# A change to a kernel

A Trainium2 kernel in Tile for eight cores. Each change is traced through the code before it is run; then its result is given, and at the end why.

## The inputs

From the reference program:

~~~python
D_MODEL = 1024
BATCH = 1
SEQ = 512
DEPTH = 1
CTX_LEN = 256
GRID_W = 64
CHUNK = 128
ROWS_PER_CHUNK = CHUNK // GRID_W
EPS = 1e-6
SSD_HEAD_DIM = 64
SSD_HEADS = D_MODEL // SSD_HEAD_DIM
SSD_WIDTH = SSD_HEADS * SSD_HEAD_DIM
SSD_GROUPS = 4
SSD_STATE = 128
SSD_CONV = 3
DT_MIN = 0.001
DT_MAX = 0.1
GN = SSD_GROUPS * SSD_STATE
N_XBC = SSD_WIDTH + 2 * GN
N_SCAN = N_XBC + 2 * SSD_HEADS
MLP_WIDTH = D_MODEL
MLP_GROUP_DIM = 128
MLP_GROUPS = MLP_WIDTH // MLP_GROUP_DIM
N_IN = N_SCAN + SSD_WIDTH + 2 * MLP_WIDTH + 2 * D_MODEL
N_EXPERTS = 16
EXPERT_FF = D_MODEL
CAPACITY_FACTOR = 2
kernel_name = 'hybrid_ssd_gmlp_ecmoe_dit_prefix'
_first_inputs = setup_float32
_narrow_inputs = setup_float32
~~~

The reference program's inputs, by name, type and shape, before any split over the cores:

~~~text
x: bfloat16 [1, 512, 1024]
c: bfloat16 [1, 1024]
ctx: bfloat16 [1, 256, 1024]
c_ctx: bfloat16 [1024]
ada_w: bfloat16 [1, 1024, 6144]
ada_b: bfloat16 [1, 6144]
norm1_w: bfloat16 [1, 1024]
norm2_w: bfloat16 [1, 1024]
w_in: bfloat16 [1, 1024, 7200]
conv_w: bfloat16 [1, 3, 2048]
conv_b: bfloat16 [1, 2048]
dt_bias: bfloat16 [1, 2, 16]
a_log: bfloat16 [1, 2, 16]
d_skip: bfloat16 [1, 16]
ssd_norm_w: bfloat16 [1, 1024]
sgu_ln_w: bfloat16 [1, 1024]
sgu_ln_b: bfloat16 [1, 1024]
w_s: bfloat16 [1, 8, 128, 128]
b_s: bfloat16 [1, 8, 128]
w_pa: bfloat16 [1, 1024, 1024]
w_pb: bfloat16 [1, 1024, 1024]
w_o: bfloat16 [1, 1024, 1024]
router_w: bfloat16 [1, 1024, 16]
w_gate: bfloat16 [1, 16, 1024, 1024]
w_up: bfloat16 [1, 16, 1024, 1024]
w_down: bfloat16 [1, 16, 1024, 1024]
final_norm_w: bfloat16 [1024]
~~~

## The kernel

This version passes the check below. Parts that the changes do not touch are left out, as marked.

~~~python
from concourse import mybir
import concourse.bass as bass
from concourse.libnrt import PhysicalAddress, get_dma_mask_from_physical, logical_to_physical_core_id
from concourse.masks import make_identity
BF = mybir.dt.bfloat16
F32 = mybir.dt.float32
I32 = mybir.dt.int32
ACT = mybir.ActivationFunctionType
ALU = mybir.AluOpType
G8 = [list(range(8))]
CORES = ("core_a", "core_b", "hbm")
EPS = 1e-6
def input_shard_spec():
    return {
        "w_s": (None, CORES, None, None),
        "b_s": (None, CORES, None),
        "sgu_ln_w": (None, CORES),
        "sgu_ln_b": (None, CORES),
        "dt_bias": (None, None, CORES),
        "a_log": (None, None, CORES),
        "d_skip": (None, CORES),
        "w_gate": (None, CORES, None, None),
# ... lines 23 to 25 left out
def kernel(tc, ins, outs):
    nc = tc.nc
    V, S, T, GP, SY = nc.vector, nc.scalar, nc.tensor, nc.gpsimd, nc.sync
# ... lines 29 to 31 left out
    with es:
        cp = es.enter_context(tc.sbuf_pool(name="cp", bufs=1))
        op = es.enter_context(tc.sbuf_pool(name="op", bufs=1))
        pp = es.enter_context(tc.psum_pool(name="pp", bufs=8))
        def sb(name, shape, dt=BF):
            return cp.tile(shape, dt, name=name)
        def ov(name, shape, dt, off):
            return op.tile(shape, dt, name=name, offset=off)
        lim = {"r0": [12288, 36864], "r0z": [0, 12288], "r2": [65536, 98304], "r1b": [36864, 65536], "r4": [98304, 114688], "r0b": [32768, 36864], "r5": [114688, 131072]}
        def rg_(name, shape, dt=BF, reg="r2"):
            n = 4 if dt in (F32, I32) else 2
            for d in shape[1:]:
                n *= d
            n = (n + 31) // 32 * 32
            o = lim[reg][0]
            lim[reg][0] += n
            assert lim[reg][0] <= lim[reg][1], (name, lim[reg])
            return op.tile(shape, dt, name=name, offset=o)
        def ps(name, dt=F32):
            return pp.tile([128, 512] if dt == F32 else [128, 1024], dt, name=name, tag="b")
        dep = mybir.DependencyInfo(mybir.DependencyClass.Sync, mybir.DependencyReason.DATA)
        queued = []
        def wload(dst, src, after=None, depth=4):
            i = SY.dma_start(out=dst, in_=src)
            if after is not None:
                tc.add_manual_dep(i.ins, after.ins.name, dep, reason="paced load")
            if len(queued) >= depth:
                tc.add_manual_dep(i.ins, queued[-depth].ins.name, dep, reason="paced load")
            queued.append(i)
            return i
        ET = mybir.EngineType
        es.enter_context(tc.manual_schedule(engines={ET.PE, ET.Activation, ET.DVE, ET.Pool, ET.SP}))
        def exchange(dst, src, pattern, kind="repeat"):
            with tc.collective(replica_groups=G8, shared_outs=[dst], sems=1) as cc:
                (recv,) = cc.sems
                inc = cc.remote_dma_broadcast_einops(dst, src, remote_sem=recv, **{kind: pattern})
                cc.wait_inc(recv, inc, acquire=[dst])
        def rsqrt(o, i, scale):
            S.activation(o, i, ACT.Ln, scale=scale, bias=epst[:])
            S.activation(o, o, ACT.Exp, scale=-0.5)
        crow = sb("crow", [24, 128])
        vrow = sb("vrow", [12, 128])
        vrow2 = sb("vrow2", [24, 128])
        S.dma_start(out=crow[0:8, :], in_=ins["c"][0, :].rearrange("(k p) -> k p", p=128))
        S.dma_start(out=crow[8:16, :], in_=ins["c_ctx"][:].rearrange("(k p) -> k p", p=128))
        S.dma_start(out=crow[16:24, :], in_=ins["norm1_w"][0, :].rearrange("(k p) -> k p", p=128))
# ... lines 78 to 93 left out
        lnw = rg_("lnw", [1, 128])
        lnb = rg_("lnb", [128, 128])
        wsr = rg_("wsr", [128, 128])
        bsr = rg_("bsr", [1, 128])
        SY.dma_start(out=wsr[:], in_=ins["w_s"][0, 0])
        SY.dma_start(out=lnb[:], in_=ins["sgu_ln_b"][0, :].partition_broadcast(128))
        ident = sb("ident", [128, 128])
        make_identity(nc, ident[:])
        onesb = sb("onesb", [128, 128])
# ... lines 103 to 105 left out
        mhalf = sb("mhalf", [128, 1], F32)
        V.memset(mhalf[:], -0.5)
        epst = sb("epst", [128, 1], F32)
        V.memset(epst[:], EPS)
        def warm(n, pw=None):
            pw = pw or ps("pw")
            for _ in range(n):
                T.matmul(pw[:].rearrange("p (c i) -> p c i", c=4), onesb[:], ident[:].unsqueeze(1).to_broadcast([128, 4, 128]), start=True, stop=True)
        tri = sb("tri", [128, 4, 128], F32)
        for q, (cm, st, base) in enumerate([(-1, 1, 0), (1, -1, 0), (1, -1, -1), (-1, 1, -1)]):
# ... lines 116 to 126 left out
        GP.dma_start(out=dtb[:], in_=ins["dt_bias"][0].partition_broadcast(128))
        alog = sb("alog", [128, 2, 2])
        GP.dma_start(out=alog[:], in_=ins["a_log"][0].partition_broadcast(128))
# ... lines 130 to 136 left out
        def xstat(c):
            src = xt[c][:] if c < 4 else ct[c - 4][:]
            if c % 2 == 0:
                S.activation(junk[:], src, ACT.Square, accum_out=ssx[:, c:c + 1])
            else:
                V.scalar_tensor_tensor(junk2[:], src, 1.0, src, op0=ALU.mult, op1=ALU.mult, accum_out=ssx[:, c:c + 1])
        def xrs(c0, n=2):
            rsqrt(rsx[:, c0:c0 + n], ssx[:, c0:c0 + n], 1.0 / 1024)
        def xnorm(c0, n=2):
            for c in range(c0, c0 + n):
                if c < 4:
                    V.tensor_scalar_mul(dxh[:, c, :], ident[:], rsx[:, c:c + 1])
                    V.scalar_tensor_tensor(dxl[:, c, :], ident[:], rsx[:, c:c + 1], dxh[:, c, :], op0=ALU.mult, op1=ALU.subtract)
                else:
                    V.tensor_scalar_mul(xr[:, c - 4, :], ct[c - 4][:], rsx[:, c:c + 1])
# ... lines 152 to 173 left out
        def xtrans(c, ks):
            for k in ks:
                for q in range(2):
                    T.matmul(pxl[k][:, c * 128:c * 128 + 128], xt[c][:, k * 128:k * 128 + 128], (dxh, dxl)[q][:, c, :], start=(q == 0), stop=(q == 1))
# ... lines 178 to 203 left out
        wgab = ov("wgab", [128, 8, 256], BF, 36864 + 5 * 2048)
# ... lines 205 to 207 left out
        WXS, WB, WC, WV, WU, WZ = range(6)
# ... lines 209 to 213 left out
        for q in (WC, WZ, WV):
            wload(win[q][:], winv[:, :, bass.ds(offs[q], 128)])
        SY.dma_start(out=adab[:, 256:768], in_=ins["ada_b"][0:1, bass.ds(pid * 512 + 2048, 512)])
        for q in range(4):
            wload(ada2[:, q * 2:q * 2 + 2, :], adav[:, q * 2:q * 2 + 2, bass.ds(pid * 512 + 2048, 512)])
        wload(win[WU][:], winv[:, :, bass.ds(offs[WU], 128)])
        for q in range(2):
            wload(wgab[:, q * 4:q * 4 + 4, :], winv[:, q * 4:q * 4 + 4, bass.ds(pid * 256 + 5152, 256)])
        xown = sb("xown", [64, 1024])
        rwb = sb("rwb", [128, 8, 16])
        SY.dma_start(out=xown[:], in_=ins["x"][0, bass.ds(pid * 64, 64), :])
        SY.dma_start(out=rwb[:], in_=ins["router_w"][0].rearrange("(k p) n -> p k n", p=128))
        wpb = ov("wpb", [128, 8, 1024], BF, 98304)
        wpa = ov("wpa", [128, 8, 1024], BF, 114688)
        wo = ov("wo", [128, 8, 1024], BF, 131072)
        wg, wu, wd = [None] * 2, [None] * 2, [None] * 2
        wg[0], wu[0] = sb("wg0", [128, 8, 1024]), sb("wu0", [128, 8, 1024])
        def bigload(t, src):
            v = src.rearrange("(k p) n -> p k n", p=128)
            for k in range(8):
                wload(t[:, k, :], v[:, k, :])
        bigload(wpb, ins["w_pb"][0])
        bigload(wpa, ins["w_pa"][0])
        bigload(wo, ins["w_o"][0])
        bigload(wg[0], ins["w_gate"][0, 0])
        bigload(wu[0], ins["w_up"][0, 0])
        xstat(4)
        xstat(5)
        xrs(4)
# ... lines 243 to 247 left out
        pl0 = ps("pl0")
        vT2 = sb("vT2", [128, 24], F32)
        n2, nws, nwf = vT2[:, 0:8], vT2[:, 8:16], vT2[:, 16:24]
        dcol = vT[:, 20:21]
        diag = rg_("diag", [128, 9, 128])
        s1 = sb("s1", [128, 2, 8], F32)
        for l in range(2):
            V.scalar_tensor_tensor(s1[:, l, :], modv[:, 8:16, l], 1.0, n1, op0=ALU.add, op1=ALU.mult)
        xmL = [ov(f"xmL{k}", [128, 512], BF, 53248 + k * 1024) for k in range(8)]
        xmC = [ov(f"xmC{k}", [128, 256], BF, 61440 + k * 512) for k in range(8)]
        def xs_mm(k):
            T.matmul(pl0[:], win[WXS][:, k, :], xmL[k][:], start=(k == 0), stop=(k == 7))
# ... lines 260 to 274 left out
        negm = sb("negm", [128, 2, 128])
# ... lines 276 to 291 left out
        GP.dma_start(out=vrow2[0:8, :], in_=ins["norm2_w"][0, :].rearrange("(k p) -> k p", p=128))
        GP.dma_start(out=vrow2[8:16, :], in_=ins["ssd_norm_w"][0, :].rearrange("(k p) -> k p", p=128))
        GP.dma_start(out=vrow2[16:24, :], in_=ins["final_norm_w"][:].rearrange("(k p) -> k p", p=128))
        GP.dma_start(out=lnw[:], in_=ins["sgu_ln_w"][0:1, :])
        GP.dma_start(out=bsr[:], in_=ins["b_s"][0, 0:1, :])
# ... lines 297 to 300 left out
        xnorm(4)
        def inproj(w, name):
            pl = ps(name)
            for k in range(8):
                T.matmul(pl[:], win[w][:, k, :], xmL[k][:], start=(k == 0), stop=(k == 7))
            return pl
        def conv_mm(q):
            pcv = ps(f"pcv{q}")
            for t in range(3):
                T.matmul(pcv[:], diag[:, q * 3 + t, :], pre[:, q, t:t + 512], start=(t == 0), stop=(t == 2))
            return pcv
# ... lines 312 to 314 left out
        pl = inproj(WB, "pl1")
# ... lines 316 to 330 left out
        pl = inproj(WC, "pl2")
# ... lines 332 to 362 left out
        dgd = rg_("dgd", [128, 128])
        V.tensor_scalar_mul(dgd[:], ident[:], dcol)
        for q in range(9):
            V.tensor_scalar_mul(diag[:, q, :], ident[:], vT[:, 8 + q:9 + q])
        pa = ps("pa")
        for q in range(2):
            dq = (dAh, dAl)[q][:].rearrange("p d c h -> p (d c h)")
            for m in range(4):
                d = m % 2
                T.matmul(pa[:, m * 12:m * 12 + 12], mask[:, m, :], dq[:, d * 12:d * 12 + 12], start=(q == 0 and m == 0), stop=(q == 1), skip_group_check=True)
            T.matmul(pa[:, 48:72], onesb[:], dq, start=False, stop=(q == 1), skip_group_check=True)
        nacum = sb("nacum", [128, 2, 6, 2], F32)
        V.tensor_scalar_mul(nacum[:].rearrange("p d c h -> p (d c h)"), pa[:, 0:24], -1.0)
        wst = sb("wst", [128, 2, 6, 2], F32)
        wstf = wst[:].rearrange("p d c h -> p (d c h)")
        S.activation(wstf, pa[:, 24:48], ACT.Exp)
        cd = sb("cd", [128, 2, 6, 2], F32)
        S.activation(cd[:].rearrange("p d c h -> p (d c h)"), pa[:, 48:72], ACT.Exp)
        V.tensor_mul(wstf, wstf, dtvf)
        E = rg_("E", [128, 2, 2, 4, 128], BF, "r0")
        L = rg_("L", [128, 2, 2, 4, 128], BF, "r0")
        pbc = {}
        for d in range(2):
            for h in range(2):
                pb_ = ps(f"pbc{d}{h}")
                pbc[d, h] = pb_
                for c in range(4):
                    T.matmul(pb_[:, c * 128:c * 128 + 128], dAh[:, d, 2 + c, h:h + 1].to_broadcast([128, 128]), mask[:, d, :], start=(c == 0), stop=False, skip_group_check=True)
                    T.matmul(pb_[:, c * 128:c * 128 + 128], dAl[:, d, 2 + c, h:h + 1].to_broadcast([128, 128]), mask[:, d, :], start=False, stop=True, skip_group_check=True)
                S.activation(E[:, d, h].rearrange("p c i -> p (c i)"), pb_[:], ACT.Exp)
        pcv = [conv_mm(0), conv_mm(1)]
        for d in range(2):
            for h in range(2):
                pb_ = pbc[d, h]
                T.matmul(pb_[:].rearrange("p (c i) -> p c i", c=4), ident[:], negm[:, d:d + 1, :].to_broadcast([128, 4, 128]), start=False, stop=True, skip_group_check=True)
        for d in range(2):
            for h in range(2):
                pb_ = pbc[d, h]
                for c in range(4):
                    S.activation(L[:, d, h, c, :], pb_[:, c * 128:c * 128 + 128], ACT.Exp, bias=nacum[:, d, 2 + c, h:h + 1])
        pcv.append(conv_mm(2))
        S.preload_act_table_set("silu_and_others")
        for q in (2, 0, 1):
            S.activation(xbc[:, q, :], pcv[q][:], ACT.Silu, bias=vT[:, 17 + q:18 + q])
        pcc = ps("pcc")
        for q in range(2):
            for t in range(3):
                T.matmul(pcc[:, q * 256:q * 256 + 256], diag[:, q * 3 + t, :], prc[:, q, t:t + 256], start=(t == 0 and q == 0), stop=(t == 2), skip_group_check=True)
        for q in range(2):
            S.activation(xbcc[:, q, :], pcc[:, q * 256:q * 256 + 256], ACT.Silu, bias=vT[:, 17 + q:18 + q])
        pz = inproj(WZ, "pz")
        zs = rg_("zs", [128, 512])
        S.activation(zs[:], pz[:], ACT.Silu)
        S.preload_act_table_set("gelu_apprx_tanh_and_others")
        CT, BT, xsT = xbc[:, 2, :], xbc[:, 1, :], xbc[:, 0, :]
        pm2 = ps("pm2")
# ... lines 419 to 431 left out
        for c in range(4):
            for k in range(8):
                T.matmul(pvv[:, c * 128:c * 128 + 128], xmL[k][:, c * 128:c * 128 + 128], win[WV][:, k, :], start=(k == 0), stop=(k == 7))
        pcb = ps("pcb")
        for c in range(4):
            T.matmul(pcb[:, c * 128:c * 128 + 128], BT[:, c * 128:c * 128 + 128], CT[:, c * 128:c * 128 + 128], start=True, stop=True)
        pxt = ps("pxt", BF)
        pbt = ps("pbt", BF)
        for q, pq in [(0, pxt), (1, pbt)]:
            for c in range(6):
                src = xbcc[:, q, c * 128:c * 128 + 128] if c < 2 else xbc[:, q, (c - 2) * 128:(c - 2) * 128 + 128]
                T.transpose(pq[:, c * 128:c * 128 + 128], src, ident[:])
        Gm = rg_("Gm", [128, 2, 2, 4, 128], BF, "r0z")
        CE = rg_("CE", [128, 2, 2, 512], BF, "r0z")
        for d in range(2):
            for h in range(2):
                V.tensor_tensor(CE[:, d, h], E[:, d, h].rearrange("p c i -> p (c i)"), CT, ALU.mult)
        xtok = rg_("xtok", [128, 6, 2, 64], BF, "r0")
        V.tensor_copy(xtok[:].rearrange("p c h f -> p (c h f)"), pxt[:, 0:768])
        Btok = rg_("Btok", [128, 6, 128], BF, "r0")
        V.tensor_copy(Btok[:].rearrange("p c n -> p (c n)"), pbt[:, 0:768])
        cb = rg_("cb", [128, 4, 128], BF, "r0")
        xst = rg_("xst", [128, 2, 6, 2, 64], BF, "r0")
        xdt = rg_("xdt", [128, 2, 4, 2, 64], BF, "r0")
        for d in range(2):
            V.tensor_tensor(xst[:, d], xtok[:], wst[:, d].unsqueeze(3).to_broadcast([128, 6, 2, 64]), ALU.mult)
            GP.tensor_tensor(xdt[:, d], xtok[:, 2:6], dtv[:, d, 2:6].unsqueeze(3).to_broadcast([128, 4, 2, 64]), ALU.mult)
        V.tensor_copy(cb[:].rearrange("p c i -> p (c i)"), pcb[:])
        for d in range(2):
            for h in range(2):
                V.tensor_tensor(Gm[:, d, h], L[:, d, h], cb[:], ALU.mult)
        vtk = rg_("vtk", [128, 4, 128], F32)
        vst = sb("vst", [128, 8], F32)
        for c in range(4):
            S.activation(vtk[:, c, :], pvv[:, c * 128:c * 128 + 128], ACT.Gelu_apprx_tanh, accum_out=vst[:, c:c + 1])
        for c in range(4):
            S.activation(junk[:, c * 128:c * 128 + 128], vtk[:, c, :], ACT.Square, accum_out=vst[:, 4 + c:5 + c])
        pu = inproj(WU, "pu")
        vsa = sb("vsa", [128, 8, 8], F32)
        exchange(vsa[:], vst[:], "R p f -> S p R f")
        ptw = ps("ptw", BF)
        T.transpose(ptw[:, 0:128], wsr[:], ident[:])
        T.transpose(ptw[:, 128:129], lnw[:], ident[0:1, 0:1])
        wsT = rg_("wsT", [128, 128])
        S.copy(wsT[:], ptw[:, 0:128])
        lnwT = sb("lnwT", [128, 1], F32)
        V.tensor_copy(lnwT[:], ptw[:, 128:129])
        pS = []
        for gq in range(3):
            pS_ = ps(f"pS{gq}")
            pS.append(pS_)
            for c2 in range(2):
                c = gq * 2 + c2
                for d in range(2):
                    T.matmul(pS_[:, c2 * 256 + d * 128:c2 * 256 + d * 128 + 128], Btok[:, c, :],
                             xst[:, d, c].rearrange("p h f -> p (h f)"), start=True, stop=True)
        def Sv(c, d, h):
            o = (c % 2) * 256 + d * 128 + h * 64
            return pS[c // 2][:, o:o + 64]
        hst = rg_("hst", [128, 2, 5, 128], F32, "r0")
        hbf = rg_("hbf", [128, 2, 4, 128], BF, "r0z")
        seqs = [[0, 1, 2, 3, 4], [1, 0, 5, 4, 3]]
        for d in range(2):
            V.tensor_copy(hst[:, d, 0, :], pS[0][:, seqs[d][0] * 256 + d * 128:seqs[d][0] * 256 + d * 128 + 128])
        uT = rg_("uT", [128, 512], F32)
        S.activation(uT[:], pu[:], ACT.Gelu_apprx_tanh)
        pbm = ps("pbm")
        T.matmul(pbm[:, 0:128], lnb[:], wsT[:], start=True, stop=False)
        T.matmul(pbm[:, 0:128], onesb[0:1, :], bsr[:], start=False, stop=True)
        pv2 = ps("pv2", BF)
        T.transpose(pv2[:, 0:24], vrow2[0:24, :], ident[0:24, 0:24])
        V.tensor_copy(vT2[:], pv2[:, 0:24])
        sgu = rg_("sgu", [128, 512])
        payg = rg_("payg", [128, 8, 2, 64])
        def gate_in(b):
            pl = ps(f"pgate{b}")
            for k in range(8):
                T.matmul(pl[:], wgab[:, k, b * 128:b * 128 + 128], xmL[k][:], start=(k == 0), stop=(k == 7))
            S.activation(payg[:, :, b, :], pl[:].rearrange("p (s t) -> p s t", s=8), ACT.Tanh, scale=0.5)
        for st in range(1, 5):
            for d in range(2):
                c = seqs[d][st]
                for h in range(2):
                    V.scalar_tensor_tensor(hst[:, d, st, h * 64:h * 64 + 64], hst[:, d, st - 1, h * 64:h * 64 + 64],
                                           cd[:, d, c, h:h + 1], Sv(c, d, h), op0=ALU.mult, op1=ALU.add)
                lc = (st - 1) if d == 0 else 4 - st
                GP.tensor_copy(hbf[:, d, lc, :], hst[:, d, st, :])
        gate_in(0)
        bmx = rg_("bmx", [128, 128], F32)
        S.copy(bmx[:], pbm[:, 0:128])
        gate_in(1)
        S.preload_act_table_set("natural_log_exp_and_others")
        vsr = sb("vsr", [128, 8], F32)
        V.tensor_reduce(out=vsr[:], in_=vsa[:].rearrange("p r f -> p f r"), op=ALU.add, axis=mybir.AxisListType.X)
        V.tensor_scalar_mul(vsr[:], vsr[:], 1.0 / 1024)
        vmu2 = sb("vmu2", [128, 4], F32)
        V.tensor_mul(vmu2[:], vsr[:, 0:4], vsr[:, 0:4])
        V.tensor_sub(vmu2[:], vsr[:, 4:8], vmu2[:])
        vrs = sb("vrs", [128, 4], F32)
        V.tensor_scalar(vmu2[:], vmu2[:], 0.0, EPS, op0=ALU.max, op1=ALU.add)
        GP.tensor_tensor(vrs[:], vmu2[:], mhalf[:, 0:1].to_broadcast([128, 4]), ALU.pow)
        py = ps("py")
        T.matmul(py[:], dgd[:], xsT, start=True, stop=False, skip_group_check=True)
        for c in range(4):
            for h in range(2):
                o = py[h * 64:h * 64 + 64, c * 128:c * 128 + 128]
                for d in range(2):
                    T.matmul(o, xdt[:, d, c, h, :], Gm[:, d, h, c, :], start=False, stop=False, skip_group_check=True)
                for d in range(2):
                    T.matmul(o, hbf[:, d, c, h * 64:h * 64 + 64], CE[:, d, h, c * 128:c * 128 + 128], start=False, stop=(d == 1), skip_group_check=True)
        g = rg_("g", [128, 512])
        V.tensor_mul(g[:], py[:], zs[:])
        vn = rg_("vn", [128, 4, 128])
        for c in range(4):
            V.tensor_scalar(vn[:, c, :], vtk[:, c, :], vsr[:, c:c + 1], vrs[:, c:c + 1], op0=ALU.subtract, op1=ALU.mult)
        pmx = ps("pmx")
        for c in range(4):
            T.matmul(pmx[:, c * 128:c * 128 + 128], vn[:, c, :], wsT[:], start=True, stop=True)
        mxl = rg_("mxl", [128, 512], F32)
        V.scalar_tensor_tensor(mxl[:].rearrange("p (c i) -> p c i", c=4), pmx[:].rearrange("p (c i) -> p c i", c=4), lnwT[:], bmx[:].unsqueeze(1).to_broadcast([128, 4, 128]), op0=ALU.mult, op1=ALU.add)
        V.tensor_mul(sgu[:], mxl[:], uT[:])
        s2 = sb("s2", [128, 8], F32)
        V.scalar_tensor_tensor(s2[:], sc2, 1.0, n2, op0=ALU.add, op1=ALU.mult)
        g1h = sb("g1h", [128, 8], F32)
        V.tensor_scalar_mul(g1h[:], g1, 0.5)
        pxo = ps("pxo", BF)
        for k in range(8):
            T.transpose(pxo[:, k * 64:k * 64 + 64], xown[:, k * 128:k * 128 + 128], ident[0:64, 0:64])
        xoT = sb("xoT", [128, 8, 64])
        S.copy(xoT[:].rearrange("p k t -> p (k t)"), pxo[:, 0:512])
        rsgu = sb("rsgu", [128, 8, 64])
        rgab = sb("rgab", [128, 8, 128])
        rg = sb("rg", [128, 8, 64])
        gab = rgab[:].rearrange("p r (b t) -> p (r b) t", b=2)
        with tc.collective(replica_groups=G8, shared_outs=[rg[:], rgab[:], rsgu[:]], sems=3) as cc:
            pat = "R p (S t) -> S p R t"
            inc = [cc.remote_dma_broadcast_einops(rg[:], g[:], remote_sem=cc.sems[0], rearrange=pat),
                   cc.remote_dma_broadcast_einops(rgab[:], payg[:].rearrange("p s b t -> p s (b t)"), remote_sem=cc.sems[1], rearrange="R p S f -> S p R f"),
                   cc.remote_dma_broadcast_einops(rsgu[:], sgu[:], remote_sem=cc.sems[2], rearrange=pat)]
            for i, rt in enumerate([rg, rgab, rsgu]):
                cc.wait_inc(cc.sems[i], inc[i], acquire=[rt[:]])
        warm(3)
        gsq = cp.tile([128, 8, 64], BF, name="gsq", tag="tsq", bufs=1)
        S.activation(gsq[:], rg[:], ACT.Square)
        gw = sb("gw", [128, 8, 64])
        V.tensor_tensor(gw[:], rg[:], nws.unsqueeze(2).to_broadcast([128, 8, 64]), ALU.mult)
        pgs = ps("pgs")
        for q in range(4):
            for k2 in range(2):
                T.matmul(pgs[:, q * 64:q * 64 + 64], onesb[:], gsq[:, q * 2 + k2, :], start=(k2 == 0), stop=(k2 == 1))
        warm(4)
        grs = sb("grs", [128, 256], F32)
        S.activation(grs[:], pgs[:, 0:256], ACT.Ln, scale=1.0 / 256, bias=epst[:])
        S.activation(grs[:], grs[:], ACT.Exp, scale=-0.5)
        gn = sb("gn", [128, 8, 64])
        V.tensor_tensor(gn[:].rearrange("p (q k) t -> p q k t", q=4), gw[:].rearrange("p (q k) t -> p q k t", q=4),
                        grs[:].rearrange("p (q t) -> p q t", q=4).unsqueeze(2).to_broadcast([128, 4, 2, 64]), ALU.mult)
        def proj(w, r, name):
            pq = [ps(f"{name}{half}") for half in range(2)]
            for kh in range(2):
                for half in range(2):
                    for k in range(kh * 4, kh * 4 + 4):
                        for b in range(4):
                            T.matmul(pq[half][:, b * 64:b * 64 + 64], w[:, k, (half * 4 + b) * 128:(half * 4 + b) * 128 + 128], r[:, k, :],
                                     start=(k == 0 and b == 0), stop=(k == 7), skip_group_check=True)
            return pq
        def hv(t, half):
            return t[:, half * 4:half * 4 + 4, :].rearrange("p k t -> p (k t)")
        t1 = cp.tile([128, 8, 64], F32, name="t1", tag="tf", bufs=2)
        t2 = cp.tile([128, 8, 64], F32, name="t2", tag="tf", bufs=2)
        mrg = sb("mrg", [128, 8, 64])
        pp_ = proj(wpa, gn, "ppa")
        for hf in range(2):
            pq = pp_[hf]
            V.scalar_tensor_tensor(hv(t1, hf), hv(gab, hf), 1.0, pq[:, 0:256], op0=ALU.add, op1=ALU.mult)
        rwf = sb("rwf", [128, 8, 16], F32)
        V.tensor_copy(rwf[:], rwb[:])
        rwp = sb("rwp", [128, 8, 16], F32)
        V.tensor_tensor(rwp[:], rwf[:], s2[:].unsqueeze(2).to_broadcast([128, 8, 16]), ALU.mult)
        rws = sb("rws", [128, 8, 16], F32)
        V.tensor_tensor(rws[:], rwf[:], sh2.unsqueeze(2).to_broadcast([128, 8, 16]), ALU.mult)
        rwr = sb("rwr", [128, 16], F32)
        V.tensor_reduce(out=rwr[:], in_=rws[:].rearrange("p k e -> p e k"), op=ALU.add, axis=mybir.AxisListType.X)
        sh2b = sb("sh2b", [128, 8])
        V.tensor_copy(sh2b[:], sh2)
        identf = sb("identf", [64, 64], F32)
        V.tensor_copy(identf[:], ident[0:64, 0:64])
        pp_ = proj(wpb, rsgu[:], "ppb")
        for hf in range(2):
            pq = pp_[hf]
            V.scalar_tensor_tensor(hv(t2, hf), hv(gab, 2 + hf), 1.0, pq[:, 0:256], op0=ALU.add, op1=ALU.mult)
            V.tensor_add(hv(mrg, hf), hv(t1, hf), hv(t2, hf))
        psh = ps("psh")
        T.matmul(psh[:, 0:16], onesf[:], rwr[:], start=True, stop=True)
        shb = sb("shb", [64, 16], F32)
        V.tensor_copy(shb[:], psh[0:64, 0:16])
        psr = ps("psr")
        for k in range(8):
            dh = k // 4
            T.matmul(psr[dh * 64:dh * 64 + 64, (k % 4) * 128:(k % 4) * 128 + 128], sh2b[:, k:k + 1].to_broadcast([128, 64]), ident[:], start=True, stop=True)
        sh2r = sb("sh2r", [128, 512])
        S.copy(sh2r[:], psr[:])
        hT = sb("hT", [128, 8, 64], F32)
        hs_ = sb("hs_", [128, 8, 64])
        hsq = cp.tile([128, 8, 64], BF, name="hsq", tag="tsq", bufs=1)
        pp_ = proj(wo, mrg, "ppo")
        for hf in range(2):
            pq = pp_[hf]
            hs = slice(hf * 4, hf * 4 + 4)
            for b in range(4):
# ... lines 642 to 644 left out
        for hf in range(2):
            hs = slice(hf * 4, hf * 4 + 4)
            V.tensor_tensor(hs_[:, hs, :], hT[:, hs, :], s2[:, hs].unsqueeze(2).to_broadcast([128, 4, 64]), ALU.mult)
        plg = ps("plg")
        for k in range(8):
            T.matmul(plg[0:64, 0:16], hT[:, k, :], rwp[:, k, :], start=(k == 0), stop=(k == 7))
        pht = ps("pht")
        for k in range(8):
            for hf in range(2):
                T.matmul(pht[hf * 64:hf * 64 + 64, 0:1], hsq[:, k, :], onesb[:, 0:1], start=(k == 0), stop=(k == 7), skip_group_check=True)
        hrt = sb("hrt", [128, 1], F32)
        rsqrt(hrt[:], pht[:, 0:1], 1.0 / 1024)
        lg = sb("lg", [64, 16], F32)
        V.scalar_tensor_tensor(lg[:], plg[0:64, 0:16], hrt[0:64], shb[:], op0=ALU.mult, op1=ALU.add)
        nmx = sb("nmx", [64, 1], F32)
        V.tensor_reduce(out=nmx[:], in_=lg[:], op=ALU.max, axis=mybir.AxisListType.X, negate=True)
        aff = sb("aff", [64, 16], F32)
        asum = sb("asum", [64, 1], F32)
        S.activation(aff[:], lg[:], ACT.Exp, bias=nmx[:], accum_out=asum[:])
        V.reciprocal(asum[:], asum[:])
        V.tensor_scalar_mul(aff[:], aff[:], asum[:])
        affr = sb("affr", [64, 8, 2], F32)
        xfo = sb("xfo", [128, 512])
        xfall = rg_("xfall", [128, 8, 512], BF, reg="r1b")
        pxf = ps("pxf")
        for k in range(8):
            dh = k // 4
            T.matmul(pxf[dh * 64:dh * 64 + 64, (k % 4) * 128:(k % 4) * 128 + 128], hs_[:, k, :], ident[:], start=True, stop=True)
        V.scalar_tensor_tensor(xfo[:], pxf[:], hrt[:], sh2r[:], op0=ALU.mult, op1=ALU.add)
        with tc.collective(replica_groups=G8, shared_outs=[affr[:], xfall[:]], sems=2) as cc:
            q0, q1 = cc.sems
            i0 = cc.remote_dma_broadcast_einops(affr[:], aff[:], remote_sem=q0, rearrange="R p (S f) -> S p R f")
            cc.wait_inc(q0, i0, acquire=[affr[:]])
            i1 = cc.remote_dma_broadcast_einops(xfall[:], xfo[:], remote_sem=q1, repeat="R p f -> S p R f")
            cc.wait_inc(q1, i1, acquire=[xfall[:]])
        wd = [ov(f"wd{e}", [128, 8, 1024], BF, e * 16384) for e in range(2)]
        wg[1] = ov("wg1", [128, 8, 1024], BF, 65536)
        wu[1] = ov("wu1", [128, 8, 1024], BF, 81920)
        for t, n, e in [(wd[0], "w_down", 0), (wg[1], "w_gate", 1), (wu[1], "w_up", 1)]:
            bigload(t, ins[n][0, e])
        wd1v = ins["w_down"][0, 1].rearrange("(k p) n -> p k n", p=128)
        for hf in range(2):
            for k in range(0, 8, 2):
                wload(wd[1][:, k:k + 2, hf * 512:hf * 512 + 512], wd1v[:, k:k + 2, hf * 512:hf * 512 + 512])
        warm(11)
        key = sb("key", [64, 8, 2], F32)
        ki = key[:].rearrange("p r e -> p (r e)").bitcast(I32)
        V.tensor_single_scalar(ki, affr[:].rearrange("p r e -> p (r e)").bitcast(I32), -512, op=ALU.bitwise_and)
# ... lines 693 to 698 left out
        Pg = rg_("Pg", [64, 8, 128], BF, reg="r0b")
        junk3 = ov("junk3", [128, 2048], BF, 49152)
        junk3b = ov("junk3b", [128, 2048], BF, 53248)
        dg = rg_("dg", [64, 2, 8, 64], F32, reg="r1b")
        pbk = [ps("pbk0"), ps("pbk0b"), ps("pbk1")]
        for q in range(3):
            for rh in range(2):
                if q != 1:
                    V.tensor_tensor(dg[:, q // 2, rh * 4:rh * 4 + 4], identf[:].unsqueeze(1).to_broadcast([64, 4, 64]),
                                    key[:, rh * 4:rh * 4 + 4, q // 2:q // 2 + 1].to_broadcast([64, 4, 64]), ALU.mult)
                T.matmul(pbk[q][:, rh * 256:rh * 256 + 256], onesf[0:64, :], dg[:, q // 2, rh * 4:rh * 4 + 4].rearrange("p r t -> p (r t)"), start=True, stop=True)
# ... lines 710 to 713 left out
        warm(4)
        def by_act(e, c, src):
            S.activation(junk3b[:, (c % 4) * 512:(c % 4) * 512 + 512], src[:], ACT.Sign, bias=ksn[:, c, e:e + 1], accum_out=rank[:, e, c:c + 1])
        def slots(e, c0):
            V.tensor_scalar(rank[:, e, c0:4], rank[:, e, c0:4], 511.0, 0.5, op0=ALU.add, op1=ALU.mult)
            for hf in range(2):
                for src in range(2):
                    V.tensor_copy(rka[hf * 64:hf * 64 + 64, e, src * 4:src * 4 + 4], rank[src * 64:src * 64 + 64, e, :])
            V.tensor_tensor(Pm[:, e], iot[:].unsqueeze(1).to_broadcast([128, 8, 64]), rka[:, e].unsqueeze(2).to_broadcast([128, 8, 64]), ALU.is_equal)
# ... lines 723 to 731 left out
        def gather(e):
            pxg = [ps(f"pxg{e}{dh}") for dh in range(2)]
            for b in range(4):
                for r in range(8):
                    for dh in range(2):
                        T.matmul(pxg[dh][:, b * 64:b * 64 + 64], xfall[dh * 64:dh * 64 + 64, r, b * 128:b * 128 + 128],
                                 Pm[dh * 64:dh * 64 + 64, e, r, :], start=(r == 0), stop=(r == 7))
            xg[e] = rg_(f"xg{e}", [128, 8, 64], BF, reg="r4")
            V.tensor_copy(hv(xg[e], 0), pxg[0][:, 0:256])
            S.copy(hv(xg[e], 1), pxg[1][:, 0:256])
        sg = [rg_(f"sg{e}", [128, 8, 64], BF, reg="r4") for e in range(2)]
        def gate(e):
            pp_ = proj(wg[e], xg[e], f"pgt{e}")
            for hf in range(2):
                S.activation(hv(sg[e], hf), pp_[hf][:, 0:256], ACT.Silu)
        def up(e):
            hid[e] = rg_(f"hid{e}", [128, 8, 64], BF, reg="r4")
            pp_ = proj(wu[e], xg[e], f"pup{e}")
            for hf in range(2):
                V.tensor_mul(hv(hid[e], hf), pp_[hf][:, 0:256], hv(sg[e], hf))
# ... lines 752 to 755 left out
        def y_evac(e, hf, p):
            V.tensor_tensor(yT[:, hf * 4:hf * 4 + 4, e * 64:e * 64 + 64], p[:, 0:256].rearrange("p (k t) -> p k t", k=4),
                            g2[:, hf * 4:hf * 4 + 4].unsqueeze(2).to_broadcast([128, 4, 64]), ALU.mult)
        def down_part(p, hf, k0):
            for k in range(k0, k0 + 4):
                for b in range(4):
                    T.matmul(p[:, b * 64:b * 64 + 64], wd[1][:, k, (hf * 4 + b) * 128:(hf * 4 + b) * 128 + 128], hid[1][:, k, :],
                             start=(k == 0 and b == 0), stop=(k == 7), skip_group_check=True)
        def turn(hf):
            pty = ps(f"pty{hf}", BF)
            for b in range(4):
                T.transpose(pty[:, b * 128:b * 128 + 128], yT[:, hf * 4 + b, :], ident[:])
            V.tensor_copy(ysb[hf][:], pty[:, 0:512])
# ... lines 769 to 779 left out
        for hf in range(2):
# ... lines 781 to 789 left out
        h2s = cp.tile([128, 8, 64], BF, name="h2s", tag="tsq", bufs=1)
        def scatter(b):
            psc = ps(f"psc{b}")
            T.matmul(psc[:], ysb[b // 4][:, (b % 4) * 128:(b % 4) * 128 + 128], PgT[:], start=True, stop=True)
            o = part[b // 2][:, :, b % 2, :]
            if b in (0, 1, 2, 4, 6):
                S.copy(o, psc[:].rearrange("p (s t) -> p s t", s=8))
            else:
                V.tensor_copy(o, psc[:].rearrange("p (s t) -> p s t", s=8))
# ... lines 799 to 812 left out
        with tc.collective(replica_groups=G8, shared_outs=[t[:] for t in rcv], sems=4) as cc:
            inc = [cc.remote_dma_broadcast_einops(rcv[q][:], part[q][:].rearrange("p s b t -> p s (b t)"), remote_sem=cc.sems[q], rearrange="R p S f -> S p R f") for q in range(4)]
            for q in range(4):
                cc.wait_inc(cc.sems[q], inc[q], acquire=[rcv[q][:]])
        def qv(t, q):
            return t[:, q * 2:q * 2 + 2, :].rearrange("p k t -> p (k t)")
# ... lines 819 to 839 left out
        def route(arm, r):
            first = arm.logical - arm.logical % 8
            src, dst = (logical_to_physical_core_id(first + q, arm.node_id_4, trn_type="TRN2") for q in (r, 0))
            pa = PhysicalAddress.from_phys(dst)
            return pa.rid, pa.pnc, get_dma_mask_from_physical(src, dst)
        with tc.collective(replica_groups=G8, shared_outs=[t[:] for t in fall], sems=2) as cc:
            for arm in tc.SwitchCoreId([ET.Pool, ET.SP, ET.Activation]):
# ... lines 847 to 851 left out
                else:
                    cc.wait_entry_barrier(synchronizes=[t[:] for t in fall])
                    total = sum(route(arm, q)[2].bit_count() for q in range(1, 8))
                    for q in range(2):
                        cc.wait_inc(cc.sems[q], total, acquire=[fall[q][:]])
                    for q in range(2):
                        for dh in range(2):
# ... lines 859 to 865 left out
~~~

## The check

Each version is built for the chip and then run in the instruction-level simulator with its race detector on. The run must end, and the outputs must be finite and agree with the reference within bounds. A version can fail by a data race, a semaphore race, a deadlock, NaN or inf, wrong values, a read of memory that it has not written, or a refusal by the build. The simulator fills memory that was never written with NaN and refuses most reads of bytes that still belong to an earlier tile. Tile gives a tile its slot at its first write; tiles of one tag take their slots in the order in which the code first writes them, while other ready work may be reordered; a deadlock over slots is found when the kernel is built.

## Change 1, to the kernel above

~~~diff
--- before.py
+++ after.py
@@ -228,15 +228,14 @@
         wo = ov("wo", [128, 8, 1024], BF, 131072)
         wg, wu, wd = [None] * 2, [None] * 2, [None] * 2
         wg[0], wu[0] = sb("wg0", [128, 8, 1024]), sb("wu0", [128, 8, 1024])
-        def bigload(t, src):
+        def bigload(t, src, after=None, first=0):
             v = src.rearrange("(k p) n -> p k n", p=128)
             for k in range(8):
-                wload(t[:, k, :], v[:, k, :])
+                wload(t[:, k, :], v[:, k, :], after=after if k == first else None)
         bigload(wpb, ins["w_pb"][0])
         bigload(wpa, ins["w_pa"][0])
         bigload(wo, ins["w_o"][0])
         bigload(wg[0], ins["w_gate"][0, 0])
-        bigload(wu[0], ins["w_up"][0, 0])
         xstat(4)
         xstat(5)
         xrs(4)
@@ -379,6 +378,14 @@
         cd = sb("cd", [128, 2, 6, 2], F32)
         S.activation(cd[:].rearrange("p d c h -> p (d c h)"), pa[:, 48:72], ACT.Exp)
         V.tensor_mul(wstf, wstf, dtvf)
+        nah = sb("nah", [128, 2, 6, 2])
+        nal = sb("nal", [128, 2, 6, 2])
+        V.tensor_copy(nah[:], nacum[:])
+        V.tensor_sub(nal[:], nacum[:], nah[:])
+        nmh = ov("nmh", [128, 2, 2, 4, 128], BF, 131072)
+        for d in range(2):
+            for h in range(2):
+                V.tensor_tensor(nmh[:, d, h], negm[:, d:d + 1, :].to_broadcast([128, 4, 128]), nah[:, d, 2:6, h:h + 1].to_broadcast([128, 4, 128]), ALU.add)
         E = rg_("E", [128, 2, 2, 4, 128], BF, "r0")
         L = rg_("L", [128, 2, 2, 4, 128], BF, "r0")
         pbc = {}
@@ -394,12 +401,12 @@
         for d in range(2):
             for h in range(2):
                 pb_ = pbc[d, h]
-                T.matmul(pb_[:].rearrange("p (c i) -> p c i", c=4), ident[:], negm[:, d:d + 1, :].to_broadcast([128, 4, 128]), start=False, stop=True, skip_group_check=True)
+                T.matmul(pb_[:], ident[:], nmh[:, d, h].rearrange("p c i -> p (c i)"), start=False, stop=False, skip_group_check=True)
+                T.matmul(pb_[:].rearrange("p (c i) -> p c i", c=4), ident[:], nal[:, d, 2:6, h:h + 1].to_broadcast([128, 4, 128]), start=False, stop=True, skip_group_check=True)
         for d in range(2):
             for h in range(2):
                 pb_ = pbc[d, h]
-                for c in range(4):
-                    S.activation(L[:, d, h, c, :], pb_[:, c * 128:c * 128 + 128], ACT.Exp, bias=nacum[:, d, 2 + c, h:h + 1])
+                S.activation(L[:, d, h].rearrange("p c i -> p (c i)"), pb_[:], ACT.Exp)
         pcv.append(conv_mm(2))
         S.preload_act_table_set("silu_and_others")
         for q in (2, 0, 1):
@@ -447,35 +454,28 @@
             for h in range(2):
                 V.tensor_tensor(CE[:, d, h], E[:, d, h].rearrange("p c i -> p (c i)"), CT, ALU.mult)
         xtok = rg_("xtok", [128, 6, 2, 64], BF, "r0")
-        V.tensor_copy(xtok[:].rearrange("p c h f -> p (c h f)"), pxt[:, 0:768])
         Btok = rg_("Btok", [128, 6, 128], BF, "r0")
-        V.tensor_copy(Btok[:].rearrange("p c n -> p (c n)"), pbt[:, 0:768])
         cb = rg_("cb", [128, 4, 128], BF, "r0")
         xst = rg_("xst", [128, 2, 6, 2, 64], BF, "r0")
         xdt = rg_("xdt", [128, 2, 4, 2, 64], BF, "r0")
+        V.tensor_copy(cb[:].rearrange("p c i -> p (c i)"), pcb[:])
+        V.tensor_copy(xtok[:].rearrange("p c h f -> p (c h f)"), pxt[:, 0:768])
+        V.tensor_copy(Btok[:].rearrange("p c n -> p (c n)"), pbt[:, 0:768])
+        for h in range(2):
+            GP.tensor_tensor(Gm[:, 0, h], L[:, 0, h], cb[:], ALU.mult)
         for d in range(2):
             V.tensor_tensor(xst[:, d], xtok[:], wst[:, d].unsqueeze(3).to_broadcast([128, 6, 2, 64]), ALU.mult)
             GP.tensor_tensor(xdt[:, d], xtok[:, 2:6], dtv[:, d, 2:6].unsqueeze(3).to_broadcast([128, 4, 2, 64]), ALU.mult)
-        V.tensor_copy(cb[:].rearrange("p c i -> p (c i)"), pcb[:])
-        for d in range(2):
-            for h in range(2):
-                V.tensor_tensor(Gm[:, d, h], L[:, d, h], cb[:], ALU.mult)
+        for h in range(2):
+            V.tensor_tensor(Gm[:, 1, h], L[:, 1, h], cb[:], ALU.mult)
         vtk = rg_("vtk", [128, 4, 128], F32)
         vst = sb("vst", [128, 8], F32)
         for c in range(4):
             S.activation(vtk[:, c, :], pvv[:, c * 128:c * 128 + 128], ACT.Gelu_apprx_tanh, accum_out=vst[:, c:c + 1])
         for c in range(4):
             S.activation(junk[:, c * 128:c * 128 + 128], vtk[:, c, :], ACT.Square, accum_out=vst[:, 4 + c:5 + c])
-        pu = inproj(WU, "pu")
         vsa = sb("vsa", [128, 8, 8], F32)
         exchange(vsa[:], vst[:], "R p f -> S p R f")
-        ptw = ps("ptw", BF)
-        T.transpose(ptw[:, 0:128], wsr[:], ident[:])
-        T.transpose(ptw[:, 128:129], lnw[:], ident[0:1, 0:1])
-        wsT = rg_("wsT", [128, 128])
-        S.copy(wsT[:], ptw[:, 0:128])
-        lnwT = sb("lnwT", [128, 1], F32)
-        V.tensor_copy(lnwT[:], ptw[:, 128:129])
         pS = []
         for gq in range(3):
             pS_ = ps(f"pS{gq}")
@@ -488,26 +488,30 @@
         def Sv(c, d, h):
             o = (c % 2) * 256 + d * 128 + h * 64
             return pS[c // 2][:, o:o + 64]
+        pu = inproj(WU, "pu")
+        uT = rg_("uT", [128, 512], F32)
+        S.activation(uT[:], pu[:], ACT.Gelu_apprx_tanh)
+        S.preload_act_table_set("natural_log_exp_and_others")
+        ptw = ps("ptw", BF)
+        T.transpose(ptw[:, 0:128], wsr[:], ident[:])
+        T.transpose(ptw[:, 128:129], lnw[:], ident[0:1, 0:1])
+        wsT = rg_("wsT", [128, 128])
+        S.copy(wsT[:], ptw[:, 0:128])
+        lnwT = sb("lnwT", [128, 1], F32)
+        S.copy(lnwT[:], ptw[:, 128:129])
+        pbm = ps("pbm")
+        T.matmul(pbm[:, 0:128], lnb[:], wsT[:], start=True, stop=False)
+        T.matmul(pbm[:, 0:128], onesb[0:1, :], bsr[:], start=False, stop=True)
+        bmx = rg_("bmx", [128, 128], F32)
+        S.copy(bmx[:], pbm[:, 0:128])
+        pv2 = ps("pv2", BF)
+        T.transpose(pv2[:, 0:24], vrow2[0:24, :], ident[0:24, 0:24])
+        S.copy(vT2[:], pv2[:, 0:24])
         hst = rg_("hst", [128, 2, 5, 128], F32, "r0")
         hbf = rg_("hbf", [128, 2, 4, 128], BF, "r0z")
         seqs = [[0, 1, 2, 3, 4], [1, 0, 5, 4, 3]]
         for d in range(2):
             V.tensor_copy(hst[:, d, 0, :], pS[0][:, seqs[d][0] * 256 + d * 128:seqs[d][0] * 256 + d * 128 + 128])
-        uT = rg_("uT", [128, 512], F32)
-        S.activation(uT[:], pu[:], ACT.Gelu_apprx_tanh)
-        pbm = ps("pbm")
-        T.matmul(pbm[:, 0:128], lnb[:], wsT[:], start=True, stop=False)
-        T.matmul(pbm[:, 0:128], onesb[0:1, :], bsr[:], start=False, stop=True)
-        pv2 = ps("pv2", BF)
-        T.transpose(pv2[:, 0:24], vrow2[0:24, :], ident[0:24, 0:24])
-        V.tensor_copy(vT2[:], pv2[:, 0:24])
-        sgu = rg_("sgu", [128, 512])
-        payg = rg_("payg", [128, 8, 2, 64])
-        def gate_in(b):
-            pl = ps(f"pgate{b}")
-            for k in range(8):
-                T.matmul(pl[:], wgab[:, k, b * 128:b * 128 + 128], xmL[k][:], start=(k == 0), stop=(k == 7))
-            S.activation(payg[:, :, b, :], pl[:].rearrange("p (s t) -> p s t", s=8), ACT.Tanh, scale=0.5)
         for st in range(1, 5):
             for d in range(2):
                 c = seqs[d][st]
@@ -515,12 +519,7 @@
                     V.scalar_tensor_tensor(hst[:, d, st, h * 64:h * 64 + 64], hst[:, d, st - 1, h * 64:h * 64 + 64],
                                            cd[:, d, c, h:h + 1], Sv(c, d, h), op0=ALU.mult, op1=ALU.add)
                 lc = (st - 1) if d == 0 else 4 - st
-                GP.tensor_copy(hbf[:, d, lc, :], hst[:, d, st, :])
-        gate_in(0)
-        bmx = rg_("bmx", [128, 128], F32)
-        S.copy(bmx[:], pbm[:, 0:128])
-        gate_in(1)
-        S.preload_act_table_set("natural_log_exp_and_others")
+                (GP.tensor_copy if st < 4 else S.copy)(hbf[:, d, lc, :], hst[:, d, st, :])
         vsr = sb("vsr", [128, 8], F32)
         V.tensor_reduce(out=vsr[:], in_=vsa[:].rearrange("p r f -> p f r"), op=ALU.add, axis=mybir.AxisListType.X)
         V.tensor_scalar_mul(vsr[:], vsr[:], 1.0 / 1024)
@@ -529,7 +528,8 @@
         V.tensor_sub(vmu2[:], vsr[:, 4:8], vmu2[:])
         vrs = sb("vrs", [128, 4], F32)
         V.tensor_scalar(vmu2[:], vmu2[:], 0.0, EPS, op0=ALU.max, op1=ALU.add)
-        GP.tensor_tensor(vrs[:], vmu2[:], mhalf[:, 0:1].to_broadcast([128, 4]), ALU.pow)
+        S.activation(vrs[:], vmu2[:], ACT.Ln)
+        S.activation(vrs[:], vrs[:], ACT.Exp, scale=-0.5)
         py = ps("py")
         T.matmul(py[:], dgd[:], xsT, start=True, stop=False, skip_group_check=True)
         for c in range(4):
@@ -537,55 +537,64 @@
                 o = py[h * 64:h * 64 + 64, c * 128:c * 128 + 128]
                 for d in range(2):
                     T.matmul(o, xdt[:, d, c, h, :], Gm[:, d, h, c, :], start=False, stop=False, skip_group_check=True)
+        for c in (1, 2, 0, 3):
+            for h in range(2):
+                o = py[h * 64:h * 64 + 64, c * 128:c * 128 + 128]
                 for d in range(2):
                     T.matmul(o, hbf[:, d, c, h * 64:h * 64 + 64], CE[:, d, h, c * 128:c * 128 + 128], start=False, stop=(d == 1), skip_group_check=True)
         g = rg_("g", [128, 512])
-        V.tensor_mul(g[:], py[:], zs[:])
+        g_i = V.tensor_mul(g[:], py[:], zs[:])
         vn = rg_("vn", [128, 4, 128])
         for c in range(4):
             V.tensor_scalar(vn[:, c, :], vtk[:, c, :], vsr[:, c:c + 1], vrs[:, c:c + 1], op0=ALU.subtract, op1=ALU.mult)
-        pmx = ps("pmx")
-        for c in range(4):
-            T.matmul(pmx[:, c * 128:c * 128 + 128], vn[:, c, :], wsT[:], start=True, stop=True)
-        mxl = rg_("mxl", [128, 512], F32)
-        V.scalar_tensor_tensor(mxl[:].rearrange("p (c i) -> p c i", c=4), pmx[:].rearrange("p (c i) -> p c i", c=4), lnwT[:], bmx[:].unsqueeze(1).to_broadcast([128, 4, 128]), op0=ALU.mult, op1=ALU.add)
-        V.tensor_mul(sgu[:], mxl[:], uT[:])
+        sgu = rg_("sgu", [128, 512])
+        payg = rg_("payg", [128, 8, 2, 64])
+        def gate_in(b):
+            pl = ps(f"pgate{b}")
+            for k in range(8):
+                T.matmul(pl[:], wgab[:, k, b * 128:b * 128 + 128], xmL[k][:], start=(k == 0), stop=(k == 7))
+            S.copy(payg[:, :, b, :], pl[:].rearrange("p (s t) -> p s t", s=8))
+        rsgu = sb("rsgu", [128, 8, 64])
+        rgab = sb("rgab", [128, 8, 128])
+        rg = sb("rg", [128, 8, 64])
+        gab = rgab[:].rearrange("p r (b t) -> p (r b) t", b=2)
+        bigload(wu[0], ins["w_up"][0, 0], after=g_i)
+        with tc.collective(replica_groups=G8, shared_outs=[rg[:], rgab[:], rsgu[:]], sems=3) as cc:
+            pat = "R p (S t) -> S p R t"
+            inc = cc.remote_dma_broadcast_einops(rg[:], g[:], remote_sem=cc.sems[0], rearrange=pat)
+            cc.wait_inc(cc.sems[0], inc, acquire=[rg[:]])
+            gate_in(0)
+            pmx = ps("pmx")
+            for c in range(4):
+                T.matmul(pmx[:, c * 128:c * 128 + 128], vn[:, c, :], wsT[:], start=True, stop=True)
+            mxl = rg_("mxl", [128, 512], F32)
+            V.scalar_tensor_tensor(mxl[:].rearrange("p (c i) -> p c i", c=4), pmx[:].rearrange("p (c i) -> p c i", c=4), lnwT[:], bmx[:].unsqueeze(1).to_broadcast([128, 4, 128]), op0=ALU.mult, op1=ALU.add)
+            V.tensor_mul(sgu[:], mxl[:], uT[:])
+            inc = cc.remote_dma_broadcast_einops(rsgu[:], sgu[:], remote_sem=cc.sems[2], rearrange=pat)
+            cc.wait_inc(cc.sems[2], inc, acquire=[rsgu[:]])
+            gsq = cp.tile([128, 8, 64], BF, name="gsq", tag="tsq", bufs=1)
+            S.activation(gsq[:], rg[:], ACT.Square)
+            gw = sb("gw", [128, 8, 64])
+            V.tensor_tensor(gw[:], rg[:], nws.unsqueeze(2).to_broadcast([128, 8, 64]), ALU.mult)
+            pgs = ps("pgs")
+            for q in range(4):
+                for k2 in range(2):
+                    T.matmul(pgs[:, q * 64:q * 64 + 64], onesb[:], gsq[:, q * 2 + k2, :], start=(k2 == 0), stop=(k2 == 1))
+            grs = sb("grs", [128, 256], F32)
+            S.activation(grs[:], pgs[:, 0:256], ACT.Ln, scale=1.0 / 256, bias=epst[:])
+            S.activation(grs[:], grs[:], ACT.Exp, scale=-0.5)
+            S.preload_act_table_set("exp_and_others")
+            gate_in(1)
+            inc = cc.remote_dma_broadcast_einops(rgab[:], payg[:].rearrange("p s b t -> p s (b t)"), remote_sem=cc.sems[1], rearrange="R p S f -> S p R f")
+            cc.wait_inc(cc.sems[1], inc, acquire=[rgab[:]])
+        gn = sb("gn", [128, 8, 64])
+        for hf in range(2):
+            V.tensor_tensor(gn[:, hf * 4:hf * 4 + 4].rearrange("p (q k) t -> p q k t", q=2), gw[:, hf * 4:hf * 4 + 4].rearrange("p (q k) t -> p q k t", q=2),
+                            grs[:, hf * 128:hf * 128 + 128].rearrange("p (q t) -> p q t", q=2).unsqueeze(2).to_broadcast([128, 2, 2, 64]), ALU.mult)
         s2 = sb("s2", [128, 8], F32)
         V.scalar_tensor_tensor(s2[:], sc2, 1.0, n2, op0=ALU.add, op1=ALU.mult)
         g1h = sb("g1h", [128, 8], F32)
         V.tensor_scalar_mul(g1h[:], g1, 0.5)
-        pxo = ps("pxo", BF)
-        for k in range(8):
-            T.transpose(pxo[:, k * 64:k * 64 + 64], xown[:, k * 128:k * 128 + 128], ident[0:64, 0:64])
-        xoT = sb("xoT", [128, 8, 64])
-        S.copy(xoT[:].rearrange("p k t -> p (k t)"), pxo[:, 0:512])
-        rsgu = sb("rsgu", [128, 8, 64])
-        rgab = sb("rgab", [128, 8, 128])
-        rg = sb("rg", [128, 8, 64])
-        gab = rgab[:].rearrange("p r (b t) -> p (r b) t", b=2)
-        with tc.collective(replica_groups=G8, shared_outs=[rg[:], rgab[:], rsgu[:]], sems=3) as cc:
-            pat = "R p (S t) -> S p R t"
-            inc = [cc.remote_dma_broadcast_einops(rg[:], g[:], remote_sem=cc.sems[0], rearrange=pat),
-                   cc.remote_dma_broadcast_einops(rgab[:], payg[:].rearrange("p s b t -> p s (b t)"), remote_sem=cc.sems[1], rearrange="R p S f -> S p R f"),
-                   cc.remote_dma_broadcast_einops(rsgu[:], sgu[:], remote_sem=cc.sems[2], rearrange=pat)]
-            for i, rt in enumerate([rg, rgab, rsgu]):
-                cc.wait_inc(cc.sems[i], inc[i], acquire=[rt[:]])
-        warm(3)
-        gsq = cp.tile([128, 8, 64], BF, name="gsq", tag="tsq", bufs=1)
-        S.activation(gsq[:], rg[:], ACT.Square)
-        gw = sb("gw", [128, 8, 64])
-        V.tensor_tensor(gw[:], rg[:], nws.unsqueeze(2).to_broadcast([128, 8, 64]), ALU.mult)
-        pgs = ps("pgs")
-        for q in range(4):
-            for k2 in range(2):
-                T.matmul(pgs[:, q * 64:q * 64 + 64], onesb[:], gsq[:, q * 2 + k2, :], start=(k2 == 0), stop=(k2 == 1))
-        warm(4)
-        grs = sb("grs", [128, 256], F32)
-        S.activation(grs[:], pgs[:, 0:256], ACT.Ln, scale=1.0 / 256, bias=epst[:])
-        S.activation(grs[:], grs[:], ACT.Exp, scale=-0.5)
-        gn = sb("gn", [128, 8, 64])
-        V.tensor_tensor(gn[:].rearrange("p (q k) t -> p q k t", q=4), gw[:].rearrange("p (q k) t -> p q k t", q=4),
-                        grs[:].rearrange("p (q t) -> p q t", q=4).unsqueeze(2).to_broadcast([128, 4, 2, 64]), ALU.mult)
         def proj(w, r, name):
             pq = [ps(f"{name}{half}") for half in range(2)]
             for kh in range(2):
@@ -600,10 +609,14 @@
         t1 = cp.tile([128, 8, 64], F32, name="t1", tag="tf", bufs=2)
         t2 = cp.tile([128, 8, 64], F32, name="t2", tag="tf", bufs=2)
         mrg = sb("mrg", [128, 8, 64])
+        gt = gab
+        for hf in range(2):
+            S.activation(gt[:, hf * 8:hf * 8 + 8], gab[:, hf * 8:hf * 8 + 8], ACT.Tanh, scale=0.5)
+        S.preload_act_table_set("natural_log_exp_and_others")
         pp_ = proj(wpa, gn, "ppa")
         for hf in range(2):
             pq = pp_[hf]
-            V.scalar_tensor_tensor(hv(t1, hf), hv(gab, hf), 1.0, pq[:, 0:256], op0=ALU.add, op1=ALU.mult)
+            V.scalar_tensor_tensor(hv(t1, hf), hv(gt, hf), 1.0, pq[:, 0:256], op0=ALU.add, op1=ALU.mult)
         rwf = sb("rwf", [128, 8, 16], F32)
         V.tensor_copy(rwf[:], rwb[:])
         rwp = sb("rwp", [128, 8, 16], F32)
@@ -619,8 +632,13 @@
         pp_ = proj(wpb, rsgu[:], "ppb")
         for hf in range(2):
             pq = pp_[hf]
-            V.scalar_tensor_tensor(hv(t2, hf), hv(gab, 2 + hf), 1.0, pq[:, 0:256], op0=ALU.add, op1=ALU.mult)
+            V.scalar_tensor_tensor(hv(t2, hf), hv(gt, 2 + hf), 1.0, pq[:, 0:256], op0=ALU.add, op1=ALU.mult)
             V.tensor_add(hv(mrg, hf), hv(t1, hf), hv(t2, hf))
+        pxo = ps("pxo", BF)
+        for k in range(8):
+            T.transpose(pxo[:, k * 64:k * 64 + 64], xown[:, k * 128:k * 128 + 128], ident[0:64, 0:64])
+        xoT = sb("xoT", [128, 8, 64])
+        S.copy(xoT[:].rearrange("p k t -> p (k t)"), pxo[:, 0:512])
         psh = ps("psh")
         T.matmul(psh[:, 0:16], onesf[:], rwr[:], start=True, stop=True)
         shb = sb("shb", [64, 16], F32)
@@ -662,7 +680,7 @@
         asum = sb("asum", [64, 1], F32)
         S.activation(aff[:], lg[:], ACT.Exp, bias=nmx[:], accum_out=asum[:])
         V.reciprocal(asum[:], asum[:])
-        V.tensor_scalar_mul(aff[:], aff[:], asum[:])
+        aff_i = V.tensor_scalar_mul(aff[:], aff[:], asum[:])
         affr = sb("affr", [64, 8, 2], F32)
         xfo = sb("xfo", [128, 512])
         xfall = rg_("xfall", [128, 8, 512], BF, reg="r1b")
@@ -681,12 +699,12 @@
         wg[1] = ov("wg1", [128, 8, 1024], BF, 65536)
         wu[1] = ov("wu1", [128, 8, 1024], BF, 81920)
         for t, n, e in [(wd[0], "w_down", 0), (wg[1], "w_gate", 1), (wu[1], "w_up", 1)]:
-            bigload(t, ins[n][0, e])
+            bigload(t, ins[n][0, e], after=aff_i if t is wg[1] else None, first=2)
         wd1v = ins["w_down"][0, 1].rearrange("(k p) n -> p k n", p=128)
         for hf in range(2):
             for k in range(0, 8, 2):
                 wload(wd[1][:, k:k + 2, hf * 512:hf * 512 + 512], wd1v[:, k:k + 2, hf * 512:hf * 512 + 512])
-        warm(11)
+        warm(13)
         key = sb("key", [64, 8, 2], F32)
         ki = key[:].rearrange("p r e -> p (r e)").bitcast(I32)
         V.tensor_single_scalar(ki, affr[:].rearrange("p r e -> p (r e)").bitcast(I32), -512, op=ALU.bitwise_and)
~~~

### Trace

1. Hunks in order.
- bigload gains `after`/`first`; the load of wu[0] leaves the early queue.
- New nah, nal (cp pool, 48 B per partition each) and nmh in pool op at offset 131072, [128,2,2,4,128] BF; four V adds write nmh.
- The mask matmul on pbc becomes two matmuls (nmh, nal); sixteen biased Exp become four.
- cb, xtok, Btok copies are reordered; Gm for d=0 goes to GP.
- pu, uT, ptw, wsT, lnwT, pbm, bmx, pv2 move after pS; several copies move to S. All PSUM tiles here use tag "b", 8 slots.
- The last hbf copy of each direction goes to S; vrs becomes Ln then Exp.
- The py loop is split; `g_i` is named.
- gate_in writes raw values; the three broadcasts are interleaved with compute in one collective, sems 0, 2, 1.
- wu[0] is loaded after g_i; Tanh is applied after the exchange in place on gab; pxo moves later.
- `aff_i` paces wg[1] from k=2; warm(13).

2. bigload: `after=after if k == first else None`. With the default after=None, no dependency is added, so wpb, wpa, wo and wg[0] queue as earlier. For wu[0], k=0 waits on g_i, and later pieces follow by SP program order plus the depth-4 pacing. g_i needs zs and py, neither of which reads wu[0]. No cycle there. For wg[1], k=2 waits on aff_i, a DVE multiply that precedes it and does not read wg[1]. Closed by `if len(queued) >= depth`, which only looks backward.

3. nmh placement. `ov("nmh", [128, 2, 2, 4, 128], BF, 131072)`: 2*2*4*128*2 = 4096 bytes, bytes 131072 to 135168 of pool op. The constants nearby: `wo = ov("wo", [128, 8, 1024], BF, 131072)` covers 131072 to 147456; each k row is 2048 bytes. So nmh covers wo[:, 0, :] and wo[:, 1, :] exactly. Does any line move the load of wo behind nmh? `bigload(wo, ins["w_o"][0])` stays in the early block, before xstat(4), as unchanged context. Its eight DMAs are written hundreds of lines before the first write of nmh.

4. Is wo dead by then? `pp_ = proj(wo, mrg, "ppo")` reads w[:, k, ...] for k = 0 to 7, long after the nmh adds. So wo is live from its first DMA until the ppo matmuls, and nmh must live inside that interval, from the V adds to the four `T.matmul(pb_[:], ident[:], nmh[:, d, h]...)`. The lifetimes overlap on the same bytes.

5. How does the code treat overlapping offsets? wd[0] at offset 0 is later loaded over the r0z and r0 regions (Gm, CE, hbf and others), and xg takes r4, which is wpb's range 98304 to 114688, with no printed manual dependency on the former users. Such reuse rests on the tile release: a tile gets its bytes at its first write, after the earlier tile there is released, and a release depends on all accessors of that tile. For nmh the earlier tile is wo.

6. Run that rule. First V add into nmh[:, 0, 0] needs wo released. The release of wo needs the last ppo matmul. That needs mrg, which needs t1 from proj(wpa, gn); gn needs rg, which needs g, hence py; py reads Gm, which reads L; L is Exp of pbc, which needs the nmh matmul, which needs the V add. The chain closes on itself. Program order closes it as well: manual_schedule covers PE and DVE, and the ppo matmuls stand after the nmh matmuls on PE, so even without the data chain PE cannot reach them.

7. Could wo take its bytes after nmh instead? Its DMAs are written first, and their SP queue position is ahead of wu[0]'s loads. The pacing only ties a load to earlier ones, and no `after` is passed for wo. Letting nmh go first would need an order that no printed line gives. If the build ignored the overlap, nmh would replace rows k=0 and 1 of wo and ppo would come out wrong; the printed use of offsets speaks for the release wait.

8. The pbc group: accumulation after Exp into E was read; start=False adds nmh then nal. Columns 0 to 511 were written before, so the bits are set; the Trainium skill's PSUM page states that a matmul without first_mm adds where the bit is set. E's read precedes the write under Tile's dependencies. negm + nah in bf16 keeps nah where the mask is zero, and nal carries the remainder. Values hold.

9. GP multiply for Gm[:, 0]: L, cb and Gm are all SBUF, legal for GpSimd; cb is copied from pcb before it. The S copies of lnwT, vT2 and wsT read PSUM and write SBUF, legal for ScalarE. hbf for st=4 is written by S from SBUF hst, and the PE read follows as a tracked dependency.

10. vrs: vmu2 is clamped at 0 and EPS added before `ACT.Ln`, so no log of zero; Exp with -0.5 gives the inverse root. The natural-log-exp set is preloaded ahead of it.

11. Gates: payg holds raw sums, and `S.activation(gt[:, hf * 8...], gab..., ACT.Tanh, scale=0.5)` covers blocks 0 to 7 and 8 to 15, all 16, before t1 and t2 read them. Each receive has its own semaphore (0, 2, 1) and its own acquire, before its reader: rg before gsq, rgab before Tanh, rsgu before ppb. gn's halves use grs columns 0:128 and 128:256, two groups each, matching.

12. PSUM tag b: pS0 to pS2 stay live while pu, ptw, pbm, pv2 and then py are taken; that is 8 tiles, and pu, ptw, pbm and pv2 are each evacuated by S without needing py. pgate0, pmx, pgs, pgate1 are each read by ops that follow at once. No slot cycle is visible there.

13. Weighing: the only fault found is nmh over live wo, and it does not depend on schedule. The forecast is that the allocation of nmh waits for the release of wo, which waits on matmuls behind nmh, so the build reports a deadlock. Wrong values or a refused read of wo's bytes are the lesser alternatives.

Verdict before the run: it deadlocks (chance of passing: 4 in 100).

### Result

The version deadlocked.

~~~text
concourse.bass_interp.DeadlockException: Deadlock detected!
Tile nmh_622 (needed by I-623, InstTensorTensor from kernel.py::388) is waiting for a slot of tag 'offset=131072 bytes=4096 bufs=1 align_bytes=32' of pool 'op' (bufs=1); live tiles on the bytes of that tag's free slots: wo_329.
If tiles on the same bytes must be live at the same time, give one of them other bytes, for example with offset= or a larger ring window.
Core 0, ins I-624, InstTensorTensor from kernel.py::388 deadlocked waiting for instruction I-623, InstTensorTensor from kernel.py::388 to start in instruction I-624
Core 0, ins I-625, InstTensorTensor from kernel.py::388 deadlocked waiting for instruction I-624, InstTensorTensor from kernel.py::388 to start in instruction I-625
Core 0, ins I-677, InstMatmult from kernel.py::404 deadlocked waiting for instruction I-623, InstTensorTensor from kernel.py::388 to complete in instruction I-677
Core 0, ins I-678, InstMatmult from kernel.py::405 deadlocked waiting for instruction I-677, InstMatmult from kernel.py::404 to start in instruction I-678
Core 0, ins I-679, InstMatmult from kernel.py::404 deadlocked waiting for instruction I-624, InstTensorTensor from kernel.py::388 to complete in instruction I-679
Core 0, ins I-679, InstMatmult from kernel.py::404 deadlocked waiting for instruction I-678, InstMatmult from kernel.py::405 to start in instruction I-679
Core 0, ins I-680, InstMatmult from kernel.py::405 deadlocked waiting for instruction I-679, InstMatmult from kernel.py::404 to start in instruction I-680
Core 0, ins I-681, InstMatmult from kernel.py::404 deadlocked waiting for instruction I-680, InstMatm
~~~

## Trying a fix

Steps 3 to 6 found it: nmh_622 at offset=131072, needed by I-623, waits on live wo_329; the cut message agrees. A repair must supply 4096 bytes free until the mask matmuls. Rows 0 and 1 of `wu[0]` suffice: change 1 loads them only after `g_i`.

~~~diff
--- before.py
+++ after.py
@@ -383,5 +383,5 @@
         V.tensor_copy(nah[:], nacum[:])
         V.tensor_sub(nal[:], nacum[:], nah[:])
-        nmh = ov("nmh", [128, 2, 2, 4, 128], BF, 131072)
+        nmh = wu[0][:, 0:2, :].rearrange("p d (h c i) -> p d h c i", h=2, c=4)
         for d in range(2):
             for h in range(2):
~~~

The view needs no slot beyond that of wu[0], whose 2 by 1024 elements match 2*2*4*128. The four adds write it, the mask matmuls read it, and the later load is a tracked overwrite that also waits on `g_i`, so no cycle remains. New risks are the five-dimension view and a fault later in the large change that the build has not yet reached, such as a slot order or the interleaved collective; neither shows in the printed lines. Chance of passing: 83 in 100.

The patched version passed the check.

The run confirms the cause and that the two rows of `wu[0]` hold the sums in time; it proves no hunk of change 1 alone, and the patched version was not run on a chip. The patch takes the overlap itself away, so `nmh` no longer waits for `wo`. It adds no new order to the load of `wu[0]`: that load already waits on `g_i`, and `g_i` comes after the mask matmuls, through `py`, `Gm` and `L`. No other printed place needs mending.

## Why change 1 failed

Of tiles placed by offset that overlap, Tile keeps the first writes in program order, each waiting for the last use of the tiles written earlier on its bytes; this is settled from the tools' source. Before the change the mask matmul read `negm`, a tile of pool `cp` with bytes of its own, so no instruction ahead of ppo waited for `wo` to be released.

On a chip. The build stops while the instructions are being ordered, so no program exists and nothing reaches a chip.

The trace in hindsight. Step 6 decided it; steps 3 and 4 supply the overlap.

Step 3 is false in one count: "written hundreds of lines before the first write of nmh". Between `bigload(wo, ins["w_o"][0])` and the first add lie about 150 lines. Step 1 is false in one item: `uT`, `pbm`, `bmx` and `pv2` do not move after `pS`. They already stood after it, and they move ahead of `hst`. Step 5 is too wide for `wd[0]`: its 16384 bytes cover `r0z` but only bytes 12288 to 16384 of `r0`. The rule that the step draws from such reuse holds.

Step 8's "keeps nah where the mask is zero" rests on left-out lines, since how `negm` is filled is not printed. The patched version computes the same values, and its outputs agreed with the reference within bounds.

Step 7's doubt is settled too: the build does not ignore the overlap, and it does not let `nmh` go before `wo`.

To carry over. When a change places a new tile at a fixed offset, list the tiles whose byte ranges overlap it, with the first write and last use of each. If the last use of a tile written earlier can only come after the new tile's first write, through data or through the order of an engine, that write waits for ever.
